# A change to a kernel

A Trainium2 kernel in raw Bass for eight cores. Each change is traced through the code before it is run; then its result is given, and at the end why.

## The inputs

From the reference program:

~~~python
D_MODEL = 1024
BATCH = 32
SEQ = 2048
DEPTH = 1
HEAD_DIM = 64
N_HEADS = D_MODEL // HEAD_DIM
N_HEADS_NA = N_HEADS // 2
N_HEADS_DIL = N_HEADS - N_HEADS_NA
GRID_W = 64
NA_ROWS_MAX = 8
NA_COLS = 16
DIL_PAIRS = ((128, 1), (512, 4), (2048, 16))
ROPE_THETA = 10000.0
N_GROUPS = 4
EXPERTS_PER_GROUP = 8
N_EXPERTS = N_GROUPS * EXPERTS_PER_GROUP
TOP_K_IN_GROUP = 2
D_EXPERT = 512
PLE_DIM = 256
EPS = 1e-6
NEG = -1e30
kernel_name = "hybrid_na_dilated_hiermoe_encoder"
def setup_inputs(seed: int = 0) -> dict:
    key = jax.random.key(seed)
    ks = jax.random.split(key, 23)
    f32 = jnp.float32
    D = D_MODEL
    na_w = N_HEADS_NA * HEAD_DIM
    dil_w = N_HEADS_DIL * HEAD_DIM
    def nrm(k, shape, sc):
        return sc * jax.random.normal(k, shape, f32)
    def gain(k, shape):
        return 1.0 + 0.05 * jax.random.normal(k, shape, f32)
    return {
        "x": nrm(ks[0], (BATCH, SEQ, D), 1.0),
        "p": nrm(ks[1], (DEPTH, BATCH, SEQ, PLE_DIM), 1.0),
        "g_attn": gain(ks[2], (DEPTH, D)),
        "w_qkv": nrm(ks[3], (DEPTH, D, 3 * D), D ** -0.5),
        "q_norm_na": gain(ks[4], (DEPTH, HEAD_DIM)),
        "k_norm_na": gain(ks[5], (DEPTH, HEAD_DIM)),
        "rpb_na": nrm(ks[6], (DEPTH, N_HEADS_NA, 2 * NA_ROWS_MAX - 1, 2 * NA_COLS - 1), 0.5),
        "q_norm_dil": gain(ks[7], (DEPTH, HEAD_DIM)),
        "k_norm_dil": gain(ks[8], (DEPTH, HEAD_DIM)),
        "g_out_na": gain(ks[9], (DEPTH, na_w)),
        "g_out_dil": gain(ks[10], (DEPTH, dil_w)),
        "w_o": nrm(ks[11], (DEPTH, D, D), D ** -0.5),
        "g_ffn": gain(ks[12], (DEPTH, D)),
        "w_router_group": nrm(ks[13], (DEPTH, D, N_GROUPS), D ** -0.5),
        "b_router_group": nrm(ks[14], (DEPTH, N_GROUPS), 0.01),
        "w_router_expert": nrm(ks[15], (DEPTH, N_GROUPS, D, EXPERTS_PER_GROUP), D ** -0.5),
        "b_router_expert": nrm(ks[16], (DEPTH, N_GROUPS, EXPERTS_PER_GROUP), 0.01),
        "w_exp_gate": nrm(ks[17], (DEPTH, N_EXPERTS, D, D_EXPERT), D ** -0.5),
        "w_exp_up": nrm(ks[18], (DEPTH, N_EXPERTS, D, D_EXPERT), D ** -0.5),
        "w_exp_down": nrm(ks[19], (DEPTH, N_EXPERTS, D_EXPERT, D), D_EXPERT ** -0.5),
        "g_ple": gain(ks[20], (DEPTH, D)),
        "w_ple_gate": nrm(ks[21], (DEPTH, D, D), D ** -0.5),
        "w_ple_proj": nrm(ks[22], (DEPTH, PLE_DIM, D), PLE_DIM ** -0.5),
    }
~~~

## The kernel

This version passes the check below. Parts that the changes do not touch are left out, as marked.

~~~python
import contextlib
import numpy as np
import concourse.bass as bass
import concourse.mybir as mybir
from concourse.bass_utils import run_bass_kernel_spmd
F32 = mybir.dt.float32
BF16 = mybir.dt.bfloat16
U8 = mybir.dt.uint8
I32 = mybir.dt.int32
ALU = mybir.AluOpType
AF = mybir.ActivationFunctionType
AX = mybir.AxisListType
S = 2048
D = 1024
NCH = 16
NCORES = 8
EPS = 1e-6
SEM_EPOCH = 12000
class Buf:
    __slots__ = ("name", "last_w", "readers", "excl")
    def __init__(self, name="", excl=False):
        self.name = name
        self.last_w = None
        self.readers = []
        self.excl = excl
# ... lines 26 to 52 left out
def _pop(h):
    top, x = h[0], h.pop()
# ... lines 55 to 69 left out
class Prog:
# ... lines 71 to 74 left out
        self.insts = []
        self.dsems = []
        self.last = {}
# ... lines 78 to 89 left out
    def op(self, eng, fn, reads=(), writes=(), dsem=None, indep=False, extra=()):
        ins = Inst(eng, fn, dsem is not None, dsem)
        deps = {}
        xr = [b for b in reads if b.excl]
        if xr:
            writes = list(writes) + xr
        if indep:
            reads_d, writes_d = (), ()
        else:
            reads_d, writes_d = reads, writes
        for b in reads_d:
            if b.last_w is not None:
                deps[id(b.last_w)] = b.last_w
        for b in writes_d:
            if b.last_w is not None:
                deps[id(b.last_w)] = b.last_w
            for r in b.readers:
                deps[id(r)] = r
        if eng in self.bar_pending:
            self.bar_pending.discard(eng)
            for d in self.bar_deps:
                if d.is_dma or d.eng != eng:
                    deps[id(d)] = d
        for d in extra:
            deps[id(d)] = d
        for d in deps.values():
            if d is ins:
                continue
            ins.odeps.append(d)
            if d.eng == "pe" and eng == "pe" and not d.is_dma and dsem is None:
                continue
            ins.deps.append(d)
            d.need_inc = True
        for b in reads:
            b.readers.append(ins)
        for b in writes:
            b.last_w = ins
            b.readers = []
        self.insts.append(ins)
        if ins.is_dma:
            if not dsem.free:
                self.dmas_since.append(ins)
        else:
            self.last[eng] = ins
        return ins
    def reorder(self, i0):
# ... lines 136 to 141 left out
        for i, x in enumerate(seg):
            if x.is_dma and x.dsem.group:
                grp.setdefault(id(x.dsem), set()).add(i)
        for i, x in enumerate(seg):
            pre = {pos[id(d)] for d in x.odeps if id(d) in pos}
            for d in x.odeps:
                if d.is_dma and d.dsem.group and not d.dsem.free:
                    pre |= grp.get(id(d.dsem), set())
# ... lines 150 to 153 left out
            if x.is_dma:
                if id(x.dsem) in lastd:
                    pre.add(lastd[id(x.dsem)])
                lastd[id(x.dsem)] = i
# ... lines 158 to 160 left out
        base = {"pe": (0.25, 0.0), "act": (0.4, 0.0), "dve": (0.4, 0.0), "pool": (0.4, 0.0), "sp": (0.35, 0.0)}
# ... lines 162 to 211 left out
    def emit(self, stack, final_wait=()):
# ... lines 213 to 236 left out
        for ins in self.insts:
            e = self.E[ins.eng]
            need = {}
            for d in ins.deps:
                key = d.sem
# ... lines 242 to 262 left out
        self.t = stack.enter_context(nc.sbuf_tensor("arena", [128, nbytes], U8))
        self.n = nbytes
        self.top = 0
        self.peak = 0
    def alloc(self, shape, dtype):
        isz = 2 if dtype == BF16 else 4
        n = int(np.prod(shape))
        size = (n * isz + 63) // 64 * 64
        off = self.top
        self.last_off = off
        self.top += size
        self.peak = max(self.peak, self.top)
        assert self.top <= self.n, f"SBUF arena overflow {self.top} > {self.n}"
        ap = self.t[:, off:off + n * isz].bitcast(dtype)
        if len(shape) == 2:
            ap = ap.rearrange("p (a b) -> p a b", a=shape[0])
        elif len(shape) == 3:
            ap = ap.rearrange("p (a b c) -> p a b c", a=shape[0], b=shape[1])
        return ap
def _rope_tables():
    half = 32
# ... lines 284 to 326 left out
def _na_bias_gather_index():
# ... lines 328 to 334 left out
    ri = np.clip(2 * dl + kr - qr + 7, 0, 14) + 0 * c
# ... lines 336 to 347 left out
NE_X = 32
NT_MAX = 256
NWB = 5
QEND = 0.88
def build_program(nseq=4):
    nc = bass.Bass("TRN2", target_bir_lowering=False)
    def din(name, shape):
        return nc.dram_tensor(name, list(shape), F32, kind="ExternalInput").ap()
    x = din("x", [nseq, S, D])
    pin = din("p", [nseq, S, 256])
# ... lines 358 to 371 left out
    c_cos = din("c_cos", [S, 32])
    c_sin = din("c_sin", [S, 32])
# ... lines 374 to 381 left out
    out = nc.dram_tensor("out", [nseq, S, D], F32, kind="ExternalOutput").ap()
    NTOK = nseq * S
# ... lines 384 to 386 left out
    NT = 2 * NTOK // 128 + NE_X
    dXM = nc.dram_tensor("dXM", [NTOK, D], F32).ap()
    dH = nc.dram_tensor("dH", [NTOK, D], BF16).ap()
    dPerm = nc.dram_tensor("dPerm", [NE_X * CAP + 4096, 2], I32).ap()
    dW = [nc.dram_tensor(f"dW{i}", [NE_X, 128, 2048], BF16).ap() for i in range(6)]
    dY = nc.dram_tensor("dY", [2 * NTOK + NE_X * 256, D], F32).ap()
    dHT = nc.dram_tensor("dHT", [NCH, 128, D], BF16).ap()
    dV = nc.dram_tensor("dV", [NCH, 128, 384], BF16).ap()
# ... lines 395 to 397 left out
    dRp = nc.dram_tensor("dRp", [NCH, 128, 256], F32).ap()
    dTbl = nc.dram_tensor("dTbl", [2 * 128, 4], I32).ap()
    P = Prog(nc)
    stack = contextlib.ExitStack()
    ARN = 212736
    ar = Arena(nc, stack, ARN)
    AR0 = nc.sbuf_base - ARN
    ps = [stack.enter_context(nc.psum_tensor(f"ps{i}", [128, 512], F32))[:, :] for i in range(8)]
    bPS = [Buf(f"ps{i}", excl=True) for i in range(8)]
    def op(eng, fn, r=(), w=(), dsem=None, indep=False, extra=(), cost=None):
        x = P.op(eng, fn, r, w, dsem, indep, extra)
        x.cost = cost
        return x
# ... lines 411 to 429 left out
    def ts(eng, o, a, s1, s2, op0, op1, r, w):
        c = 0.25 if eng == "pool" else 0.12 + 0.00062 * fe(o)
        if s2 is None:
# ... lines 433 to 438 left out
    def cp(eng, o, i, r, w):
        if eng == "act":
            op("act", lambda e: e.copy(out=o, in_=i), r, w, cost=0.17 + 0.00083 * fe(o))
        else:
            op(eng, lambda e: e.tensor_copy(out=o, in_=i), r, w, cost=0.14 + 0.00107 * fe(o))
# ... lines 444 to 466 left out
    run = ar.alloc([5, NE_X], F32)
    persist_top = ar.top
# ... lines 469 to 479 left out
    gat, got = (ar.alloc([8], F32) for _ in range(2))
    setup_top = ar.top
    OT = [None, ar.alloc([4, S], BF16)]
    v23_top = ar.top
    V23 = [ar.alloc([NCH, 384], BF16) for _ in range(2)]
    dead_off = ar.top
# ... lines 486 to 513 stand in the diff
    bQK = [[Buf(f"qk{i}_{c}") for c in range(NCH)] for i in range(2)]
    bV = [[Buf(f"v{i}_{c}") for c in range(NCH)] for i in range(2)]
    bV23 = [Buf("v2"), Buf("v3")]
    bHT = [Buf() for _ in range(3)]
    bE = [Buf() for _ in range(3)]
    bPm = [Buf() for _ in range(6)]
    bEB = [Buf(), Buf()]
    bNf, bQb, bRp, bS8, bRb, bHt = ([Buf(), Buf()] for _ in range(6))
    bBt, bSqT, bJ, bL, bRt = (Buf() for _ in range(5))
    bHTf = [Buf() for _ in range(4)]
    bLT = Buf()
    bXT = [Buf() for _ in range(3)]
    bCol = [Buf() for _ in range(6)]
    bOT = [[[Buf() for _ in range(4)] for _ in range(4)] for _ in range(2)]
# ... lines 528 to 530 left out
    bDW, bDH, bPerm = Buf("dW"), Buf("dH"), Buf("perm")
    bDHs = [Buf(), Buf()]
    bXM = [Buf() for _ in range(NCK)]
    bDHT = [Buf() for _ in range(NCH)]
    bDV = [Buf() for _ in range(NCH)]
# ... lines 536 to 548 left out
    sHl = [P.dma_sem(f"hl{i}") for i in range(3)]
# ... lines 550 to 557 left out
    sWi = [P.dma_sem(f"wi{i}", free=True) for i in range(NWB)]
    sSet = [P.dma_sem(f"set{i}") for i in range(8)]
# ... lines 560 to 572 left out
    cp("dve", ident_b, ident_f, [bC], [bC2])
    ts("dve", gain_na[:, 0:256], gain_na[:, 0:256], 0.125, None, ALU.mult, None, [bC], [bC2])
    ts("dve", run[:, 0, :], crow[:, 0:32], float(CAP), None, ALU.mult, None, [bC], [bRun])
    for i in range(2):
        for z in (64, 256):
            op("pool", lambda e, i=i, z=z: e.memset(VT[i][:, :, z:z + 64], 1.0), [], bV[i])
    ncast = [0]
    def cast_part():
        n = ncast[0]
        if n >= 6 * NE_X:
            return
        ncast[0] += 1
        e, m = n // 6, n % 6
        src = (w_eg, w_eu, w_ed)[m // 2][e, :, 2048 * (m % 2):2048 * (m % 2) + 2048]
        op("pool", lambda en: en.dma_start(out=dW[m][e], in_=src), [], [bDW], sCast, True, (P.last["act"],))
# ... lines 588 to 591 left out
    def setup_steps():
        st = []
        ar.top = setup_top
        wf = [ar.alloc([4, 768], F32) for _ in range(2)]
        wb = ar.alloc([8, 768], BF16)
        XB = bV23 + [b for r in bOT[1] for b in r]
        qk1 = QKT[1].rearrange("p a t -> p (a t)")
        cs = qk1[:, 6144:8192].bitcast(F32).rearrange("p (a c j) -> p a c j", a=2, c=NCH)
        gd = sqT.rearrange("p a t -> p (a t)")[:, 0:512].bitcast(F32)
        tb = ar.alloc([NCH, 4, 64], F32).rearrange("p c (m t) j -> p c m t j", m=2)
        assert ar.top <= setup_end
# ... lines 603 to 619 left out
        def rp():
            for t in range(2):
                for m in range(2):
                    for h in range(2):
# ... lines 624 to 628 left out
                        stt(o, cs[:, m], sc, g.unsqueeze(1).to_broadcast([128, NCH, 32]), ALU.mult, ALU.mult,
# ... lines 630 to 656 left out
        ar.top = setup_top
# ... lines 658 to 681 left out
    QA, QB, M0, M1 = 4, 5, 6, 7
    SB = [0, 1]
# ... lines 684 to 686 left out
    def load_wo(g):
        dma("sp", Wo.rearrange("p k n -> p (k n)"), dWo[g], [bDWo[g]], [bWo], sWo_)
    def qkv_steps(s, p, par):
        is_na = p < 2
# ... lines 691 to 729 left out
        def post2(c):
            i = c % 2
            tt("dve", nf[i].rearrange("p (h d) -> p h d", h=8), ps[QA].rearrange("p (h d) -> p h d", h=8),
               s8[i].unsqueeze(2).to_broadcast([128, 8, 64]), ALU.mult, [bPS[QA], bS8[i]], [bNf[i]])
            if is_na:
                tt("dve", qb[i], nf[i], gain_na, ALU.mult, [bNf[i]] + CONST, [bQb[i]])
            else:
                for t in range(2):
                    v = nf[i][:, 256 * t:256 * t + 256].rearrange("p (h u j) -> p h u j", h=4, u=2)
                    b = Bt[:, 256 * t:256 * t + 256].rearrange("p (h u j) -> p h u j", h=4, u=2)
                    for u in range(2):
                        sg = rope[i][:, 1, t, 32 * u:32 * u + 32].unsqueeze(1).to_broadcast([128, 4, 32])
                        tt("dve", b[:, :, u, :], v[:, :, 1 - u, :], sg, ALU.mult, [bNf[i], bRp[i]], [bBt])
                    v4 = nf[i][:, 256 * t:256 * t + 256].rearrange("p (h j) -> p h j", h=4)
                    cg = rope[i][:, 0, t, :].unsqueeze(1).to_broadcast([128, 4, 64])
                    tt("dve", v4, v4, cg, ALU.mult, [bNf[i], bRp[i]], [bNf[i]])
                tt("dve", qb[i], nf[i], Bt, ALU.add, [bNf[i], bBt], [bQb[i]])
        def tr_(c):
            i = c % 2
            pt = ps[QB].bitcast(BF16)[:, 512:1024]
            for j in range(4):
                tr(pt[:, j * 128:(j + 1) * 128], qb[i][:, j * 128:(j + 1) * 128], ident_b, [bQb[i]] + CONST, [bPS[QB]])
            cp("act", QKT[par][:, :, c * 128:(c + 1) * 128], pt.rearrange("p (a t) -> p a t", a=4),
               [bPS[QB]], [bQK[par][c]])
        st = []
# ... lines 755 to 758 left out
        if not is_na:
            st.append(lambda: rload(0))
        for c in range(NCH + 1):
            if c < NCH:
                if p == 0:
                    if c + 2 < NCH:
                        st.append(lambda c=c: xload(c + 2))
                    if c + 1 < NCH:
                        st.append(lambda c=c: norm(c + 1))
                elif c + 2 < NCH:
                    st.append(lambda c=c: hload(c + 2))
                if not is_na and c + 1 < NCH:
# ... lines 771 to 775 left out
            if c < NCH:
                st.append(lambda c=c: post2(c))
        return st
    def v_lhsT(base, c, hl):
        a = base[:, c, :]
        o = 192 * (hl // 2) + 64 * (hl % 2)
        return a[:, o:o + 128]
    def units(p, hl, half):
        groups = []
        if p < 2:
            tiles, touched = [], set()
            for kc in range(NCH):
                for qc in range(8 * half, 8 * half + 8):
# ... lines 789 to 791 left out
            for g0 in range(0, len(tiles), 4):
                g = tiles[g0:g0 + 4]
                its, ms = [], []
                for j, (kc, qc, t) in enumerate(g):
                    if its and its[-1]["kc"] == kc and its[-1]["q"] + its[-1]["n"] == 128 * qc:
                        its[-1]["n"] += 128
                    else:
                        its.append(dict(kc=kc, q=128 * qc, n=128, c0=128 * j))
# ... lines 800 to 803 left out
                for it in its:
                    it["outs"] = []
                    qs = it["q"] - 1024 * half
                    for i in range(it["n"] // 128):
# ... lines 808 to 810 left out
                        o = it["outs"]
# ... lines 812 to 816 left out
                groups.append((its, ms))
# ... lines 818 to 823 left out
        for r in range(16):
            raw.append(dict(pat=2, r=r, kt=0, a=64 * half, b=64 * half + 64, st=16))
        p2 = []
        for r in range(4):
            for kt in range(4):
                a, b = win(kt, 256 * half, 256 * half + 256, 512)
# ... lines 830 to 832 left out
        for kt in range(16):
            a, b = win(kt, 1024 * half, 1024 * half + 1024, 2048)
            if a < b:
                p1.append(dict(pat=0, r=0, kt=kt, a=a, b=b, st=1))
        if half == 1:
# ... lines 838 to 850 left out
        for g in groups:
            ms = []
            for it in g:
# ... lines 854 to 858 left out
                it["outs"] = []
                L = 512 // it["st"]
                base = (1024 // it["st"]) * half
                a, b = it["a"] - base, it["b"] - base
                b0 = a
                while a < b:
                    e = min(b, (a // L + 1) * L)
                    it["outs"].append((a // L, (a % L) * it["st"] + it["r"], it["st"], e - a, it["c0"] + a - b0))
# ... lines 867 to 873 stand in the diff
        allq = bQK[par]
        gctr = attn_ctr
        def eb_load(hl):
            h8 = 4 * (p % 2) + hl
            dma("sp", EB[hl % 2].rearrange("p t f -> p (t f)"), dEB[h8], [bDEB[h8]], [bEB[hl % 2]], sEBl[hl % 2])
        def mk_s(g, n, hl):
            its, ms = g
            pair, sub = hl // 2, hl % 2
            rows = slice(64 * sub, 64 * sub + 64)
            kT = QKT[par][rows, 2 + pair, :]
            qT = QKT[par][rows, pair, :]
            def go():
                bk = SB[n % 2]
                width = 0
                for it in its:
                    o = ps[bk][:, it["c0"]:it["c0"] + it["n"]]
                    if is_na:
                        lk = kT[:, 128 * it["kc"]:128 * it["kc"] + 128]
                        rq = qT[:, it["q"]:it["q"] + it["n"]]
                        rd = [allq[it["kc"]]] + [allq[it["q"] // 128 + i] for i in range(it["n"] // 128)]
                    else:
                        f = it["st"]
                        k3 = kT.rearrange("p (i f) -> p f i", f=f)[:, it["r"], :]
                        q3 = qT.rearrange("p (i f) -> p f i", f=f)[:, it["r"], :]
                        lk = k3[:, 128 * it["kt"]:128 * it["kt"] + 128]
                        rq = q3[:, it["a"]:it["b"]]
                        rd = allq if f > 1 else [allq[it["kt"]]] + [allq[i] for i in range(it["a"] // 128, (it["b"] + 127) // 128)]
                    mm(o, lk, rq, True, True, rd, [bPS[bk]])
                    width = it["c0"] + it["n"]
                e_ = Eb[n % 3]
                act(e_[:, 0:width], ps[bk][:, 0:width], AF.Exp, [bPS[bk]], [bE[n % 3]])
                pm = Pb[n % 6]
                for m in ms:
                    if is_na:
                        c0, ln, t0 = m
                        tt("dve", pm[:, c0:c0 + 128 * ln].rearrange("p (t f) -> p t f", f=128),
                           e_[:, c0:c0 + 128 * ln].rearrange("p (t f) -> p t f", f=128), EB[hl % 2][:, t0:t0 + ln, :],
                           ALU.mult, [bE[n % 3], bEB[hl % 2]], [bPm[n % 6]])
                    else:
                        c0, ln, x0, w = m
                        mk = Mx[:, x0:x0 + w]
                        if ln == 1:
                            tt("dve", pm[:, c0:c0 + w], e_[:, c0:c0 + w], mk, ALU.mult, [bE[n % 3], bTri], [bPm[n % 6]])
                        else:
                            tt("dve", pm[:, c0:c0 + ln * w].rearrange("p (t f) -> p t f", f=w),
                               e_[:, c0:c0 + ln * w].rearrange("p (t f) -> p t f", f=w),
                               mk.unsqueeze(1).to_broadcast([128, ln, w]), ALU.mult, [bE[n % 3], bTri], [bPm[n % 6]])
            return go
        def mk_pv(g, n, hl, seen, left):
            its, _ = g
            def go():
                pm = Pb[n % 6]
                for it in its:
                    if is_na:
                        lv, rv = v_lhsT(VT[par], it["kc"], hl), bV[par][it["kc"]]
                    elif it["pat"] == 0:
                        lv, rv = v_lhsT(VT[par], it["kt"], hl), bV[par][it["kt"]]
                    else:
                        vi = it["pat"] - 1
                        lv = v_lhsT(V23[vi], 4 * it["r"] + it["kt"] if vi == 0 else it["r"], hl)
                        rv = bV23[vi]
                    for (bk, o0, f, n_, c0) in it["outs"]:
                        b = OB[bk]
                        if f == 1:
                            o = ps[b][:, o0:o0 + n_]
                        else:
                            o = ps[b].rearrange("p (i f) -> p f i", f=f)[:, o0 % f, o0 // f:o0 // f + n_]
                        left[bk] -= 1
                        mm(o, lv, pm[:, c0:c0 + n_], bk not in seen, left[bk] == 0, [bPm[n % 6], rv], [bPS[b]])
                        seen.add(bk)
            return go
        def mk_fin(hl, half):
            pair, sub = hl // 2, hl % 2
            gp = 2 * (p % 2) + pair
            def go():
                for bk in range(2):
                    b = OB[bk]
                    ro = slice(64 * sub, 64 * sub + 64)
                    rdn = slice(64 - 64 * sub, 128 - 64 * sub)
                    q4 = 2 * half + bk
                    r_ = rb[bk]
                    act(r_[ro, :], ps[b][rdn, :], AF.Ln, [bPS[b]], [bRb[bk]])
                    act(r_[ro, :], r_[ro, :], AF.Exp, [bRb[bk]], [bRb[bk]], scale=-1.0)
                    tt("dve", OT[group][ro, gp, 512 * q4:512 * q4 + 512], ps[b][ro, :], r_[ro, :], ALU.mult,
                       [bPS[b], bRb[bk]], [bOT[group][gp][q4]])
# ... lines 959 to 983 stand in the diff
            if events[i][0] != cur:
                st.append([])
                cur = events[i][0]
            st[-1].append(events[i][2])
        return [lambda l=l: [f() for f in l] for l in st]
    attn_ctr = [0]
    def v23_load():
        for vi, f in ((0, 4), (1, 16)):
            if vi == 0:
                for kt in range(4):
                    src = dV[4 * kt:4 * kt + 4].rearrange("c p n -> (c p) n").rearrange("(p r) n -> p r n", r=4)
                    dst = V23[0].rearrange("p (r k) n -> p k r n", k=4)[:, kt]
                    dma("sp", dst, src, bDV, [bV23[0], *bHTf, bL, bRt, bLT], sV23[0])
# ... lines 997 to 1010 stand in the diff
                for pr in range(4):
                    mm(ps[sb][:, c4:c4 + 1], sqT[:, pr, 128 * c4:128 * c4 + 128], ones_b[:, 0:1], pr == 0, pr == 3,
                       [bSqT] + CONST, [bPS[sb]])
            act(col[2], ps[sb][:, 0:4], AF.Ln, [bPS[sb]] + CONST, [bCol[2]], scale=1.0 / 512, bias=epsc)
            act(col[2], col[2], AF.Exp, [bCol[2]], [bCol[2]], scale=-0.5)
# ... lines 1016 to 1022 stand in the diff
                xs = X[:, 512 * db:512 * db + 512]
                stt(xs, ps[m], col[2][:, c % 4:c % 4 + 1], xs, ALU.mult, ALU.add, [bPS[m], bCol[2], bXT[c % 3]], [bXT[c % 3]])
            dma("sp", dst[c], X, [bXT[c % 3]], [bXM[s * NCH + c]], sXs[c % 3])
        def ffn_a(c):
            i = c % 2
            X = XT[c % 3]
            cl = col[3 + i][:, 0:1]
            act(junk, X, AF.Square, [bXT[c % 3]], [bJ, bCol[3 + i]], accum_out=cl)
            rsqrt(cl, 1, bCol[3 + i], 1.0 / D)
            stt(htmp[i], X, cl, g_ffn_bc, ALU.mult, ALU.mult, [bXT[c % 3], bCol[3 + i]] + CONST, [bHt[i]])
# ... lines 1033 to 1049 stand in the diff
            for t in range(4):
                tr(ps[b0 + 1][:, 36 * t:36 * t + 36], LgT[0:36, 128 * t:128 * t + 128], ident_f[0:36, 0:36],
                   [bLT] + CONST, [bPS[b0 + 1]])
            tt("dve", Lg, ps[b0 + 1][:, 0:144].rearrange("p (t j) -> p t j", j=36),
               brow.unsqueeze(1).to_broadcast([128, 4, 36]), ALU.add, [bPS[b0 + 1]] + CONST, [bL])
        for c in chunks:
            if c == chunks[0]:
                st.append(lambda c=c: (load(c), load(c + 1)))
            if c % 4 == 0:
                st.append(lambda c=c: stat(c // 4))
            st.append(lambda c=c: ((load(c + 2) if c + 2 <= chunks[-1] else None), wo(c)))
            if g == 1:
                st.append(lambda c=c: ffn_a(c))
# ... lines 1063 to 1071 stand in the diff
        L = Lg
        def b3(ap2, n):
            return ap2.unsqueeze(2).to_broadcast([128, 4, n])
        def one_first(o, v, m, n):
            tt("dve", o, v, b3(m, n), ALU.is_equal, rd, wr)
            t = R[9][:, :, 0:n]
            tt("dve", t, o, crow[:, 256:256 + n].unsqueeze(1).to_broadcast([128, 4, n]), ALU.mult, rd, wr)
# ... lines 1079 to 1118 left out
        c0 = 4 * G
        w1 = tokw[:, 0, c0:c0 + 4, 1].bitcast(F32)
        wrw = wr + [bWts[G]]
# ... lines 1122 to 1124 left out
        tt("dve", w2, e21, w1, ALU.mult, rd + [bWts[G]], wrw)
        for g in range(4):
            gb = b3(goh[:, :, g], 8)
            tt("dve", rA[0][:, :, 8 * g:8 * g + 8], oh1, gb, ALU.mult, rd, wr)
            tt("dve", rA[1][:, :, 8 * g:8 * g + 8], oh2, gb, ALU.mult, rd, wr)
        tt("dve", rO, rA[0], rA[1], ALU.add, rd, wr)
        Of = rO.rearrange("p c e -> p (c e)")
        mm(ps[M1][:, 0:128], tri, Of, True, True, rd + [bTri], [bPS[M1]])
        mm(ps[M1][:, 128:256], ones_b, Of, True, True, rd, [bPS[M1]])
        tot = ps[M1][:, 128:256].rearrange("p (c e) -> p c e", e=NE_X)
        for c in range(4):
            tt("dve", run[:, c + 1, :], run[:, c, :], tot[:, c, :], ALU.add, [bRun, bPS[M1]], [bRun])
        tt("dve", rk[0], ps[M1][:, 0:128].rearrange("p (c e) -> p c e", e=NE_X), run[:, 0:4, :], ALU.add,
           [bRun, bPS[M1]], wr)
        for k in range(2):
            tt("dve", rk[1], rk[0], rA[k], ALU.mult, rd, wr)
            red(posE[:, k, c0:c0 + 4], rk[1], ALU.add, rd, [bPos])
        cp("dve", posI[:, :, c0:c0 + 4], posE[:, :, c0:c0 + 4], [bPos], [bPosS[G]])
        cp("dve", run[:, 0, :], run[:, 4, :], [bRun], [bRun])
        for k in range(2):
            for c in range(4):
                cc = c0 + c
                op("pool", lambda e, k=k, cc=cc: e.indirect_dma_start(
                    out=dPerm[:, :], out_offset=bass.IndirectOffsetOnAxis(ap=posI[:, k, cc:cc + 1], axis=0),
                    in_=tokw[:, k, cc, :], in_offset=None), [bPosS[G], bWts[G]] + CONST, [], sSc, False,
                   (stmp["zero"],))
    def merge(streams):
        prog = []
        for i, (l, a, b) in enumerate(streams):
            for j in range(len(l)):
                prog.append((a + (b - a) * (j + 0.5) / len(l), i, j))
        for _, i, j in sorted(prog):
            streams[i][0][j]()
# ... lines 1158 to 1164 left out
    def setup_phase():
# ... lines 1166 to 1169 left out
        cnt = ar.alloc([NE_X], F32)
        T = ar.alloc([NE_X], F32)
        big = ar.alloc([NE_X, RPE], F32)
        stt(cnt, eid, -float(CAP), run[:, 0, :], ALU.mult, ALU.add, rd, wr)
        tt("dve", big, cnt.unsqueeze(2).to_broadcast([128, NE_X, RPE]),
           crow[:, 32:32 + RPE].unsqueeze(1).to_broadcast([128, NE_X, RPE]), ALU.is_gt, rd, wr)
        red(T, big, ALU.add, rd, wr)
        ts("dve", T, T, 1.0, None, ALU.max, None, rd, wr)
        E = [ar.alloc([NE_X], F32) for _ in range(2)]
        cp("dve", E[0], T, rd, wr)
        cur = 0
        for sh in (1, 2, 4, 8, 16):
            a, b = E[cur], E[1 - cur]
            cp("dve", b[:, 0:sh], a[:, 0:sh], rd, wr)
# ... lines 1184 to 1188 left out
        cmp = ar.alloc([2, NE_X], F32)
        cmpm = ar.alloc([2, NE_X], F32)
        tmp = ar.alloc([2, NE_X], F32)
# ... lines 1192 to 1194 left out
        Eb = Ec.unsqueeze(1).to_broadcast([128, 2, NE_X])
        tt("dve", cmp, jc.unsqueeze(2).to_broadcast([128, 2, NE_X]), Eb, ALU.is_ge, rd, wr)
        tt("dve", cmpm, jm.unsqueeze(2).to_broadcast([128, 2, NE_X]), Eb, ALU.is_ge, rd, wr)
        def lookup(o, c3, rowvec):
            tt("dve", tmp, c3, rowvec.unsqueeze(1).to_broadcast([128, 2, NE_X]), ALU.mult, rd, wr)
            red(o, tmp, ALU.add, rd, wr)
        ej, ejm, it, row, tf = (ar.alloc([2], F32) for _ in range(5))
# ... lines 1202 to 1209 left out
        cp("dve", rowI, row, rd, [bRow])
# ... lines 1211 to 1213 left out
        scat = [i for i in P.insts if i.dsem is sSc]
# ... lines 1215 to 1228 left out
        ts("dve", tb[:, :, 1], tf, float(NWB - 1), None, ALU.add, None, rd, wr)
        lookup(tf, cmp, crow[:, 192:224])
        ts("dve", tb[:, :, 2], tf, 2048.0 * (NWB - 1), None, ALU.add, None, rd, wr)
        lookup(tf, cmp, crow[:, 224:256])
        cp("dve", tb[:, :, 3], tf, rd, wr)
        cp("dve", tbi, tb, rd, wr)
# ... lines 1235 to 1237 left out
        for k in range(2):
# ... lines 1239 to 1242 left out
            cp("dve", pf[0:n, 0, :], pg[k][0:n, :, 0], [bpg[k]], [rt])
            cp("dve", pf[0:n, 1, :], pg[k][0:n, :, 1].bitcast(F32), [bpg[k]], [rt])
# ... lines 1245 to 1247 left out
            cp("dve", dstI[:, 128 * k:128 * k + n], tk, [bPS[2 * k]], [bPermI])
# ... lines 1249 to 1254 left out
            cp("dve", permI[:, 128 * k:128 * k + n], g1[:, 0:n], [rt], [bPermI])
            cp("dve", slotw[:, 128 * k:128 * k + n], ps[2 * k + 1][:, 0:n], [bPS[2 * k + 1]], [bPermI])
        return Bv
    def own(name, a, b):
        ar.alloc([a, b], BF16)
        t = nc.alloc_sbuf_tensor_at(name, [128, a * b], BF16, offset=AR0 + ar.last_off)
        return t[:, :].rearrange("p (a b) -> p a b", a=a)
    def expert_phase(W, bW0, mid):
# ... lines 1263 to 1281 left out
        def t_(j):
# ... lines 1283 to 1285 left out
            cp("act", hGT[j % 2], pT.rearrange("p (k t) -> p k t", k=8), [bPS[0]], [bHt[j % 2]])
# ... lines 1287 to 1299 left out
        def wmm(o, lhsT, j, k, st, sp, r, w, extra=()):
            def fn(e):
                if j not in regs:
                    for jo in list(regs):
# ... lines 1304 to 1306 left out
                    v = nc.values_load(tblI[0:1, 4 * j + 3:4 * j + 4], engines=[e.engine], min_val=0,
                                       max_val=2048 * (NWB - 1), skip_runtime_bounds_check_because=WHY)
                    regs[j] = (v, temps("PE", i0, nc.next_id(), True))
                i0 = nc.next_id()
                bi = e.matmul(o, lhsT=lhsT, rhs=W[k // 4][:, bass.ds(regs[j][0] + (k % 4) * 512, 512)], start=st, stop=sp)
                made = temps("PE", i0, nc.next_id(), False)
                free(e, made[-1:])
                regs[j][1].extend(made[:-1])
# ... lines 1315 to 1321 stand in the diff
            h = hGT[j % 2]
            for k in range(8):
                wmm(ps[pg][:, :], h[:, k, :], j, k, k == 0, k == 7, [bHt[j % 2], bTbl], [bPS[pg]], ex)
                ex = ()
            for k in range(8):
                wmm(ps[pu][:, :], h[:, k, :], j, 8 + k, k == 0, k == 7, [bHt[j % 2]], [bPS[pu]])
            act(sl[j % 2], ps[pg][:, :], AF.Silu, [bPS[pg]], [bSl[j % 2]])
            stt(av[j % 2], ps[pu][:, :], slotw[:, j:j + 1], sl[j % 2], ALU.mult, ALU.mult,
                [bPS[pu], bSl[j % 2], bPermI], [bAv[j % 2]])
        def ta(j):
# ... lines 1332 to 1334 left out
            cp("act", aT[j % 2], pA[:, 0:512].rearrange("p (k t) -> p k t", k=4), [bPS[1]], [bAt[j % 2]])
        def dn(j):
            y = Yt[j % 3]
            for db in range(2):
                b = 6 + db
                for f in range(4):
                    ex = ()
                    if db == 0 and f == 0 and j - (NWB - 1) in wdma[1]:
                        ex = (wdma[1][j - (NWB - 1)],)
                    dlast[j] = wmm(ps[b][:, :], aT[j % 2][:, f, :], j, 16 + 2 * f + db, f == 0, f == 3,
                                   [bAt[j % 2]], [bPS[b]], ex)
                cp("dve", y[:, db * 512:(db + 1) * 512], ps[b][:, :], [bPS[b]], [bYt[j % 3]])
            scatter(dY[:, :], y, dstI[:, j:j + 1], [bYt[j % 3], bPermI], [bYd[j % 3]], sY[j % 3])
        def wload(j):
            st = {}
            for m in range(6):
                def fn(e, m=m):
                    i0 = nc.next_id()
                    if m == 0:
                        st["v"] = [nc.values_load(tblI[0:1, 4 * j + i:4 * j + i + 1], engines=[e.engine], min_val=0,
                                                  max_val=mx, skip_runtime_bounds_check_because=WHY)
                                   for i, mx in ((0, 1), (1, 31), (2, 2048 * (NWB - 1)))]
                        st["t"] = []
                    v = st["v"]
                    bi = e.dma_start(out=W[m][:, bass.ds(v[2], 2048)],
                                     in_=dW[m][bass.ds(v[1], 1), :, :].rearrange("o p f -> (o p) f"), cond=v[0])
# ... lines 1361 to 1383 left out
    def final_phase(Wpg, Wpp, bWp):
# ... lines 1385 to 1425 left out
        def hrow(c):
            cp("act", h3[c % 2], XM[c % NX], [bXl[c % NX]], [bH3[c % 2]])
        def trans(c):
# ... lines 1429 to 1432 left out
            cp("act", h3T[n], pt.rearrange("p (k t) -> p k t", k=8), [bPS[n]], [bH3T[n]])
# ... lines 1434 to 1437 left out
            cp("act", pTb[n], p2[:, 0:256].rearrange("p (k t) -> p k t", k=2), [bPS[2 + n]], [bPTb[n]])
        def gate(c, db):
            n = c % 2
            pg, pp = 4 + db, 6 + db
            for k in range(2):
                mm(ps[pp][:, :], pTb[n][:, k, :], Wpp[:, k, db * 512:(db + 1) * 512], k == 0, k == 1,
                   [bPTb[n], bWp], [bPS[pp]])
            for k in range(8):
                mm(ps[pg][:, :], h3T[n][:, k, :], Wpg[:, k, db * 512:(db + 1) * 512], k == 0, k == 7,
                   [bH3T[n], bWp], [bPS[pg]])
        def outp(c, db):
            o = ost[c % 3]
            cs = slice(db * 512, (db + 1) * 512)
            act(sg[db], ps[4 + db][:, :], AF.Sigmoid, [bPS[4 + db], bSq[c % 4]], [bSg[db]], scale=sq[c % 4])
            tt("dve", sg[db], ps[6 + db][:, :], sg[db], ALU.mult, [bPS[6 + db], bSg[db]], [bSg[db]])
            tt("dve", o[:, cs], sg[db], XM[c % NX][:, cs], ALU.add, [bSg[db], bXl[c % NX]], [bOs[c % 3]])
# ... lines 1454 to 1481 left out
    cp("dve", tokw[:, 0, :, 0], tokF, [bXT[0]], [bC2])
    ts("dve", tokw[:, 1, :, 0], tokF, float(NTOK), None, ALU.add, None, [bXT[0]], [bC2])
    setup, late = setup_steps()
    iS = len(P.insts)
    merge([(qkv_steps(0, 0, 0), 0.0, 1.0), (setup, 0.0, 0.95)])
    P.reorder(iS)
    P.barrier()
# ... lines 1489 to 1500 stand in the diff
                q.append(lambda t=t: load_wp((t + 2) % 4))
            streams.append((q, 0.0, QEND))
        if p == 2:
            load_wo(0)
            streams.append((wo_steps(s, 0, list(range(16))), 0.0, 0.95))
        elif p < 2 and s > 0:
            if p == 0:
                load_wo(1)
# ... lines 1509 to 1536 stand in the diff
    permI = ar.alloc([256], I32)
    dstI = ar.alloc([256], I32)
    slotw = ar.alloc([256], F32)
    tblI = ar.alloc([NT_MAX * 4], I32)
    g_bc3 = ar.alloc([D], F32)
    Wpg = ar.alloc([8, D], BF16)
    Wpp = ar.alloc([2, D], BF16)
    bWp = Buf("wple")
    bG3 = Buf("g3")
    mark_c = ar.top
# ... lines 1547 to 1553 left out
    def mid(j):
        if j == 3:
            dma("pool", Wpp, w_pp.rearrange("(k p) n -> p k n", p=128), [], [bWp], sWp, True)
# ... lines 1557 to 1560 left out
        if 0 <= k < 8 and (j - 11) % 4 == 0:
            ts("dve", Wpg[:, k, :], wpt[k % 2], gpl[:, k:k + 1], None, ALU.mult, None, [bWt[k % 2], bGp], [bWp])
    expert_phase(W6, bW0, mid)
    assert ar.top <= dead_off
    P.barrier()
    ar.top = mark_c
    iC = len(P.insts)
    final_phase(Wpg, Wpp, bWp)
    P.reorder(iC)
    fw = finals
    P.emit(stack, final_wait=fw)
    build_program.info = dict(ninst=len(P.insts), nwait=P.nwait, nsem=P.nsem, sbuf_peak=ar.peak)
    return nc
def _host_inputs(inp, nseq_per_core, ncores):
    f32 = lambda a: np.ascontiguousarray(np.asarray(a, dtype=np.float32))
    cos, sin = _rope_tables()
    ri, ci = _na_bias_gather_index()
    rpb = np.asarray(inp["rpb_na"], dtype=np.float32)[0]
    biasg = rpb[:, ri, ci].reshape(8, 128, 7 * 128)
# ... lines 1580 to 1601 left out
    cpz[:, :, 0] = (2 * nseq_per_core * S + 128 * (np.arange(128) // 4))[:, None] + np.arange(128)[None, :]
    cp2 = np.zeros((128, 32, 2), np.float32)
    cp2[:, :, 0] = 2 * nseq_per_core * S + 4096 + np.arange(4096).reshape(128, 32)
# ... lines 1605 to 1614 left out
    crow[0, 128:160] = step(lambda e: min(e + NWB - 1, 31))
    crow[0, 160:192] = step(lambda e: 1.0 if e <= 32 - NWB else 0.0)
    crow[0, 192:224] = step(lambda e: 2048 * ((e + NWB - 1) % NWB))
    crow[0, 224:256] = step(lambda e: 2048 * (e % NWB))
# ... lines 1619 to 1665 left out
def kernel(**inputs):
    B = np.asarray(inputs["x"]).shape[0]
    nseq = B // NCORES
    nc = build_program(nseq=nseq)
    maps = _host_inputs(inputs, nseq, NCORES)
    res = run_bass_kernel_spmd(nc, maps, core_ids=list(range(NCORES)))
    outs = [np.asarray(r["out"], dtype=np.float32) for r in res.results]
    return np.concatenate(outs, axis=0)
~~~

## The check

Each version is built for the chip and then run in the instruction-level simulator with its race detector on. The run must end, and the outputs must be finite and agree with the reference within bounds. A version can fail by a data race, a semaphore race, a deadlock, NaN or inf, wrong values, a read of memory that it has not written, or a refusal by the build. The simulator fills memory that was never written with NaN and refuses most reads of bytes that still belong to an earlier tile.

## Change 1, to the kernel above

~~~diff
--- before.py
+++ after.py
@@ -486,28 +486,30 @@
     OT[0] = ar.alloc([4, S], BF16)
     setup_end = ar.top
     Wp = ar.alloc([8, 768], BF16)
-    QKT = [ar.alloc([4, S], BF16) for _ in range(2)]
-    VT = [ar.alloc([NCH, 384], BF16) for _ in range(2)]
     hT = [ar.alloc([8, 128], BF16) for _ in range(3)]
-    Eb = [ar.alloc([512], BF16) for _ in range(3)]
-    Pb = [ar.alloc([512], BF16) for _ in range(6)]
     EB = [ar.alloc([NT_NA, 128], BF16) for _ in range(2)]
     nf = [ar.alloc([512], F32) for _ in range(2)]
     Bt = ar.alloc([512], F32)
     qb = [ar.alloc([512], BF16) for _ in range(2)]
     rope = [ar.alloc([2, 2, 64], F32) for _ in range(2)]
     s8 = [ar.alloc([8], F32) for _ in range(2)]
+    late_off = ar.top
+    QK1, VT1 = ar.alloc([4, S], BF16), ar.alloc([NCH, 384], BF16)
+    Eb = [ar.alloc([512], BF16) for _ in range(3)]
+    Pb = [ar.alloc([512], BF16) for _ in range(6)]
     rb = [ar.alloc([512], F32) for _ in range(2)]
+    last_off = ar.top
+    QKT = [ar.alloc([4, S], BF16), QK1]
+    VT = [ar.alloc([NCH, 384], BF16), VT1]
     mainA_top = ar.top
-    ar.top = v23_top
-    hTf = ar.alloc([8, 512], F32)
-    Lg = ar.alloc([4, 36], F32)
-    LgT = ar.alloc([512], F32)
-    rtmp = ar.alloc([10, 4, 8], F32)
-    rA = [ar.alloc([4, NE_X], F32) for _ in range(2)]
-    rO = ar.alloc([4, NE_X], BF16)
-    rk = [ar.alloc([4, NE_X], F32) for _ in range(2)]
-    assert ar.top <= dead_off
+    def rt_set(top, lim):
+        ar.top = top
+        r = (ar.alloc([8, 512], F32), ar.alloc([4, 36], F32), ar.alloc([512], F32), ar.alloc([10, 4, 8], F32),
+             [ar.alloc([4, NE_X], F32) for _ in range(2)], ar.alloc([4, NE_X], BF16),
+             [ar.alloc([4, NE_X], F32) for _ in range(2)])
+        assert ar.top <= lim
+        return r
+    RT = [rt_set(v23_top, dead_off), rt_set(last_off, mainA_top)]
     ar.top = mainA_top
     bC, bTri, bC2 = Buf("consts"), Buf("tri"), Buf("consts2")
     bWp, bWo = Buf("wp"), Buf("wo")
@@ -867,7 +869,7 @@
                     a = e
             res.append((g, ms))
         return res
-    def attn_steps(s, p, par):
+    def attn_steps(s, p, par, by_half=False):
         group = p // 2
         is_na = p < 2
         st = []
@@ -959,25 +961,25 @@
             return go
         events = []
         base = 0
-        for hl in range(4):
-            for half in range(2):
-                gs = units(p, hl, half)
-                ng = len(gs)
-                left = {0: 0, 1: 0}
-                for its, _ in gs:
-                    for it in its:
-                        for o in it["outs"]:
-                            left[o[0]] += 1
-                seen = set()
-                if is_na and half == 0:
-                    events.append((base - 8, 0, lambda hl=hl: eb_load(hl)))
-                for i, g in enumerate(gs):
-                    n = gctr[0]
-                    gctr[0] += 1
-                    events.append((base + i, 1, mk_s(g, n, hl)))
-                    events.append((base + 4 + (i * (ng - 2)) // ng, 2, mk_pv(g, n, hl, seen, left)))
-                events.append((base + 4 + ((ng - 1) * (ng - 2)) // ng, 3, mk_fin(hl, half)))
-                base += ng
+        for hl, half in ([(h, f) for f in range(2) for h in range(4)] if by_half else
+                         [(h, f) for h in range(4) for f in range(2)]):
+            gs = units(p, hl, half)
+            ng = len(gs)
+            left = {0: 0, 1: 0}
+            for its, _ in gs:
+                for it in its:
+                    for o in it["outs"]:
+                        left[o[0]] += 1
+            seen = set()
+            if is_na and half == 0:
+                events.append((base - 8, 0, lambda hl=hl: eb_load(hl)))
+            for i, g in enumerate(gs):
+                n = gctr[0]
+                gctr[0] += 1
+                events.append((base + i, 1, mk_s(g, n, hl)))
+                events.append((base + 4 + (i * (ng - 2)) // ng, 2, mk_pv(g, n, hl, seen, left)))
+            events.append((base + 4 + ((ng - 1) * (ng - 2)) // ng, 3, mk_fin(hl, half)))
+            base += ng
         order = sorted(range(len(events)), key=lambda i: (events[i][0], events[i][1], i))
         cur = None
         for i in order:
@@ -997,14 +999,16 @@
             else:
                 src = dV.rearrange("c p n -> (c p) n").rearrange("(p r) n -> p r n", r=16)
                 dma("sp", V23[1], src, bDV, [bV23[1], *bHTf, bL, bRt, bLT], sV23[1])
-    def wo_steps(s, g, chunks, tail=False):
+    def wo_steps(s, g, chunks, tail=0):
         st = []
+        hTf, Lg, LgT = RT[1 if tail else 0][0:3]
+        bFree = bQK[0] + bV[0] if tail else []
         src = x[s].rearrange("(c p) d -> c p d", p=128) if g == 0 else dXM[s * S:(s + 1) * S].rearrange("(c p) d -> c p d", p=128)
         dst = dXM[s * S:(s + 1) * S].rearrange("(c p) d -> c p d", p=128)
         def load(c):
             dma("sp", XT[c % 3], src[c], [bXM[s * NCH + c]] if g else [], [bXT[c % 3]], sXl_[c % 3])
         def stat(q4):
-            sb = SB[0] if tail else M0
+            sb = SB[0] if tail == 2 else M0
             for pr in range(4):
                 act(sqT[:, pr, :], OT[g][:, pr, 512 * q4:512 * q4 + 512], AF.Square, [bOT[g][pr][q4]], [bSqT])
             for c4 in range(4):
@@ -1016,7 +1020,7 @@
         def wo(c):
             X = XT[c % 3]
             for db in range(2):
-                m = (2 * (c % 2) + db) if tail else M0 + db
+                m = (2 * (c % 2) + db) if tail == 2 else M0 + db
                 for pr in range(4):
                     mm(ps[m], OT[g][:, pr, 128 * c:128 * c + 128], Wo[:, pr, 512 * db:512 * db + 512], pr == 0, pr == 3,
                        [bOT[g][pr][c // 4], bWo], [bPS[m]])
@@ -1033,17 +1037,17 @@
             dma("pool", dH[s * S + c * 128:s * S + (c + 1) * 128, :], htmp[i], [bHt[i]], [bDHs[i]], sDh[i])
         def ffn_b(c):
             i = c % 2
-            b0 = (QA + 2 * i) if tail else M0
+            b0 = (QA + 2 * i) if tail == 2 else (QA if tail else M0)
             for k in range(8):
                 m = b0 + k // 4
                 tr(ps[m][:, (k % 4) * 128:(k % 4 + 1) * 128], htmp[i][:, k * 128:(k + 1) * 128], ident_f,
                    [bHt[i]] + CONST, [bPS[m]])
             q, o = c % 4, slice((c % 4) * 128, (c % 4) * 128 + 128)
-            cp("act", hTf[:, 0:4, o], ps[b0].rearrange("p (k t) -> p k t", k=4), [bPS[b0]], [bHTf[q]])
-            cp("dve", hTf[:, 4:8, o], ps[b0 + 1].rearrange("p (k t) -> p k t", k=4), [bPS[b0 + 1]], [bHTf[q]])
+            cp("act", hTf[:, 0:4, o], ps[b0].rearrange("p (k t) -> p k t", k=4), [bPS[b0]], [bHTf[q]] + bFree)
+            cp("dve", hTf[:, 4:8, o], ps[b0 + 1].rearrange("p (k t) -> p k t", k=4), [bPS[b0 + 1]], [bHTf[q]] + bFree)
         def ffn_c(c):
             i = c % 2
-            b0 = (QA + 2 * i) if tail else M0
+            b0 = (QA + 2 * i) if tail == 2 else (QA if tail else M0)
             for k in range(8):
                 mm(ps[b0][0:36, :], Wr[:, k, :], hTf[:, k, :], k == 0, k == 7, bHTf + CONST, [bPS[b0]])
             cp("act", LgT[0:36, :], ps[b0][0:36, :], [bPS[b0]], [bLT])
@@ -1063,9 +1067,10 @@
                 st.append(lambda c=c: ffn_b(c))
                 if c % 4 == 3:
                     st.append(lambda c=c: ffn_c(c))
-                    st.append(lambda c=c: route(s * 4 + c // 4))
+                    st.append(lambda c=c: route(s * 4 + c // 4, 1 if tail else 0))
         return st
-    def route(G):
+    def route(G, ri):
+        Lg, _, rtmp, rA, rO, rk = RT[ri][1:]
         R = [rtmp[:, i, :, :] for i in range(10)]
         rd = [bL, bRt] + CONST
         wr = [bRt]
@@ -1315,7 +1320,7 @@
                 return bi
             return op("pe", fn, r, w, None, False, extra)
         def gu(j):
-            ex = [bW0[6 * j + 5]] if j < NWB else []
+            ex = [max((bW0[j, m] for m in range(6)), key=P.insts.index)] if j < NWB else []
             if j - (NWB - 1) in wdma[0]:
                 ex.append(wdma[0][j - (NWB - 1)])
             pg, pu = 2 + j % 2, 4 + j % 2
@@ -1489,12 +1494,37 @@
     iA = len(P.insts)
     load_wp(1)
     nslot = 4 * nseq
+    W6 = [nc.alloc_sbuf_tensor_at(f"wx{m}", [128, NWB * 2048], BF16, offset=AR0 + dead_off + NWB * 4096 * m)
+          for m in range(6)]
+    assert dead_off + NWB * 24576 <= ARN
+    par1 = (nslot - 1) % 2
+    assert par1 == 1
+    dead = [[bWp] + bHT + bEB + bNf + [bBt] + bQb + bRp + bS8, bQK[1] + bV[1] + bE + bPm + bRb,
+            bQK[0] + bV[0] + bHTf + [bL, bLT, bRt]]
+    for i in range(4):
+        dead[0] += bOT[0][i]
+    pieces = [(e, m) for e in range(NWB) for m in range(6)]
+    def zone(q):
+        t = dead_off + NWB * 4096 * q[1] + 4096 * q[0] + 4096
+        return (t > late_off) + (t > last_off)
+    pieces.sort(key=zone)
+    n0, n1 = (sum(zone(q) <= z for q in pieces) for z in (0, 1))
+    bW0 = {}
+    def prefill():
+        e, m = pieces[len(bW0)]
+        dd = {}
+        for b in sum(dead[0:zone((e, m)) + 1], []):
+            for d in ([b.last_w] if b.last_w is not None else []) + b.readers:
+                dd[id(d)] = d
+        bW0[e, m] = op("sp", lambda en: en.dma_start(out=W6[m][:, 2048 * e:2048 * e + 2048], in_=dW[m][e]),
+                       [bDW], [Buf()], sWi[e], False, list(dd.values()) + [P.last["act"]])
     for t in range(nslot):
         s, p = t // 4, t % 4
         streams = []
         if p >= 2:
             v23_load()
-        streams.append((attn_steps(s, p, t % 2), 0.0, 1.0))
+        last = t == nslot - 1
+        streams.append((attn_steps(s, p, t % 2, last), 0.0, 1.0))
         if t + 1 < nslot:
             q = qkv_steps((t + 1) // 4, (t + 1) % 4, (t + 1) % 2)
             if t + 2 < nslot:
@@ -1509,28 +1539,18 @@
             streams.append((wo_steps(s - 1, 1, list(range(8 * p, 8 * p + 8))), 0.0, 0.95))
         if t == 0:
             streams.append((late, 0.0, 0.6))
+        if last:
+            while ncast[0] < 6 * NE_X:
+                cast_part()
+            load_wo(1)
+            streams.append((wo_steps(s, 1, list(range(8)), 1), 0.52, 1.0))
+            streams.append(([prefill] * n0, 0.3, 1.0))
         ncp = -(-6 * NE_X // (nslot - 1))
         streams.append(([cast_part] * ncp, 0.0, 1.0))
         merge(streams)
-    while ncast[0] < 6 * NE_X:
-        cast_part()
-    load_wo(1)
-    dead = [bWp] + bQK[0] + bQK[1] + bV[0] + bV[1] + bHT + bE + bPm + bEB + bNf + [bBt] + bQb + bRp + bS8 + bRb
-    for i in range(4):
-        dead += bOT[0][i]
-    dd = {}
-    for b in dead:
-        for d in ([b.last_w] if b.last_w is not None else []) + b.readers:
-            dd[id(d)] = d
-    W6 = [nc.alloc_sbuf_tensor_at(f"wx{m}", [128, NWB * 2048], BF16, offset=AR0 + dead_off + NWB * 4096 * m)
-          for m in range(6)]
-    assert dead_off + NWB * 24576 <= ARN
-    bW0 = []
-    def prefill():
-        e, m = len(bW0) // 6, len(bW0) % 6
-        bW0.append(op("sp", lambda en: en.dma_start(out=W6[m][:, 2048 * e:2048 * e + 2048], in_=dW[m][e]),
-                      [bDW], [Buf()], sWi[e], False, list(dd.values()) + [P.last["act"]]))
-    merge([(wo_steps(nseq - 1, 1, list(range(16)), True), 0.0, 1.0), ([prefill] * (6 * NWB), 0.0, 0.9)])
+    merge([(wo_steps(nseq - 1, 1, list(range(8, 16)), 2), 0.0, 1.0), ([prefill] * (n1 - n0), 0.0, 0.8)])
+    while len(bW0) < 6 * NWB:
+        prefill()
     P.reorder(iA)
     P.barrier()
     ar.top = persist_top
~~~

### Trace

1. Hunks in order.
   - Arena: QKT[1]/VT[1], Eb, Pb and rb move after `late_off`. QKT[0]/VT[0] become last, after `last_off`. `RT` holds two sets of router scratch.
   - `attn_steps` gets `by_half`, which makes the half the outer loop.
   - `wo_steps`: `tail` is 0, 1 or 2 and selects scratch and banks. hTf copies also write `bFree`.
   - `route` takes `ri`.
   - `gu` waits on the latest of six pieces of `bW0`, now a dict.
   - Main loop: W6, `dead`, `zone` and `prefill` are defined before it. The last slot gains `load_wo(1)`, wo for chunks 0-7 and `n0` prefills.
   - After the loop: chunks 8-15 with `n1 - n0` prefills, then the rest.

2. Space. RT[1] starts at `last_off`. It takes hTf 16384, Lg 576, LgT 2048, rtmp 1280, rA 1024, rO 256 and rk 1024, together 22592. QKT[0] + VT[0] is 16384 + 12288 = 28672, so the assert holds. The set of main tensors is only permuted, so `mainA_top` is as before. RT[0] is the old placement. `RT[ri][1:]` has six members for six names, and `RT[...][0:3]` gives hTf, Lg, LgT.

3. Is QKT[0]/VT[0] dead while RT[1] is written? With nseq = 4, nslot = 16 and t = 15 has par 1. Slot 14 (par 0) was the last reader, and qkv traced in slot 14 wrote par 1. The hTf copies write `[bHTf[q]] + bFree` with `bFree = bQK[0] + bV[0]`, so they depend on every reader of both. Lg, LgT, rtmp and the others lie over VT[0] and do not name bV[0]. LgT is written from ps[b0], whose matmuls read all of `bHTf`, that is, copies that waited for bV[0]. Lg follows through the transposes of LgT. Route operations read `bL` or follow `bRt`. The chain holds through reordering, because each link is a recorded dependence.

4. Does V23 still get protected? `v23_load` at t = 15 writes bHTf, bL, bRt and bLT, so it waits for the last RT[0] users. The last slot then uses RT[1], so V23 can be read during its wo work. Both sets share the Buf names, which adds waits and removes none.

5. Trace order of the last slot: can `stat(0)` be recorded before the half-0 finishers? That would bind it to an old bOT writer and give wrong values. `units` is partly left out, so the group counts cannot be formed exactly. With ng groups per unit and equal halves, the last half-0 finisher sits at 3·ng + 4 + ((ng-1)(ng-2))//ng.
   - For ng = 10 that is 41 of 82 steps, fraction (41 + 0.5)/82 = 0.506.
   - The wo list has 1 + 2 + 8 + 16 + 4 = 31 steps, so stat(0) is at 0.52 + 0.48·1.5/31 = 0.543.
   - If half 0 had 11 groups and half 1 had 10, the finisher is index 45 of 86, fraction 0.529, still before 0.543.
   
   A larger ng moves the finisher nearer to 0.5. stat(1) comes later and reads q4 = 1, also half 0. Only a markedly unequal split would break this, and the printed unit windows are symmetric in form. gp 0,1 of OT[1] come from slot 14 and gp 2,3 from slot 15.

6. by_half itself: `left` and `seen` are made anew for each (hl, half) and passed into the closures. mk_fin writes by hl and half. `eb_load` applies only when `is_na`. The next unit's first matmul on banks OB depends on the finisher through the exclusive bPS. Closed.

7. PSUM banks in slot 15. Attention holds SB = 0,1 and OB. wo and stat with tail 1 use M0 + db = 6,7. ffn_b and ffn_c use QA, QA+1 = 4,5, free because no qkv runs at t = 15. route uses M1 = 7. Each access names its bPS, and excl turns reads into writes, so two engines on one bank are ordered, as the Trainium skill's PSUM page requires by bank and quadrant. With tail 2 the banks equal the old tail.

8. load_wo(1) at t = 15: its write of bWo waits for slot 14's wo matmuls. `dXM` rows were written by slot 14 and bXM carries that. Chunks 0-7 load up to 7 by `c + 2 <= chunks[-1]`; the tail starts with load(8), load(9) into XT[2] and XT[0], ordered by bXT. route(12), route(13) precede 14 and 15, chained by bRun.

9. Prefill zones. The piece end is `dead_off + 20480·m + 4096·e + 4096`. If NT_NA is 7, as the 7·128 bias width suggests, late_off is dead_off + 48768 and last_off is dead_off + 90752.
   - m = 0,1 and (0,2) end at 45056 at most: zone 0, n0 = 11.
   - (1,2), ending at 49152, through (1,4), ending at 90112: zone 1, n1 = 22.
   - (2,4), ending at 94208, and the remaining seven: zone 2.
   
   For other NT_NA the formula still classifies by end byte.
   Zone 0 covers OT[0], Wp, hT, EB, nf, Bt, qb, rope and s8. All are in dead[0] and none is used in slot 15: dilated attention reads no EB, and wo of group 0 ran whole in slot 14.
   Zone 1 adds bQK[1], bV[1], bE, bPm and bRb, taken after attention is traced.
   A piece straddling a border is in the later zone and takes all earlier lists.

10. RT[1] is live through the tail and lies in zone 2. Could a zone-2 load overwrite it? The tail merge issues exactly `n1 - n0` pieces, all ending at or below last_off. The rest are traced after the merge, and dead[2] holds bHTf, bL, bLT, bRt, bQK[0], bV[0]. Printed readers of RT[1] name one of these: the Of matmuls use `rd`, `red(posE...)` uses `rd`, and the LgT transposes use bLT. The scatters read posI and tokw only. Lines 1079 to 1118 are left out. Closed on the printed lines.

11. dW contents. `cast_part` is drained before the first prefill; ncp = 13 and 15·13 = 195 ≥ 192, so the drain is already empty. The prefill reads bDW, whose last writer is the last cast. Whether sCast is a group semaphore is not printed, but no cast is issued afterwards, so the full count stands for all of them. No write of dW follows.

12. Semaphore sWi[e]: six DMAs share it, spread over zones. The skill's DMA page warns that an intermediate count does not say which DMA landed. The only printed wait is in gu, on `max(..., key=P.insts.index)`, the last of the six. `reorder` keeps same-semaphore order through `lastd`, and gu is traced after `P.reorder(iA)`, so the wait is for 6·16 = 96. Expert 1, for instance, has pieces in zones 0, 1 and 2, and the maximum is its zone-2 piece. The old rule "m = 5 is last" is no longer needed.

13. Deadlock: a prefill on sp waits for casts and for earlier operations, all traced before it. The recorded dependences point backwards. For a prefill's wait, group expansion could close a cycle only if a group member depended, directly or through other instructions, on a prefill. Zone 0's owners have no later DMAs, and cast extras are older act operations. No cycle appears.

14. Names: W6 is allocated at explicit addresses from AR0, fixed earlier. `e, m` are locals of each prefill call, so the lambda binds correctly. The while loop completes 30 pieces. Use of `bW0` in left-out lines of expert_phase cannot be tested.

15. Weighing. No fault follows from the printed lines. The riskiest new access is RT[1] over QKT[0]/VT[0] and under W6; it is closed by `[bHTf[q]] + bFree` on entry, and by dead[2] with the final while loop on exit. The remaining doubts are the 0.52 start against unseen group counts and left-out uses of bW0. The forecast is a pass.

Verdict before the run: it passes the check (chance of passing: 86 in 100).

### Result

The version passed the check. It also gave the right result on a Trainium2 chip.

## Why change 1 passed

A near version produced NaN or inf:

~~~text
NonfiniteError: arena has 31 nan elements, 0.189208984375%
~~~

From that version to this one (the hunks that bear on the fault; 3 others are left out):

~~~diff
--- before.py
+++ after.py
@@ -496,19 +495,20 @@
     s8 = [ar.alloc([8], F32) for _ in range(2)]
     late_off = ar.top
-    QKT.append(ar.alloc([4, S], BF16))
-    VT.append(ar.alloc([NCH, 384], BF16))
+    QK1, VT1 = ar.alloc([4, S], BF16), ar.alloc([NCH, 384], BF16)
     Eb = [ar.alloc([512], BF16) for _ in range(3)]
     Pb = [ar.alloc([512], BF16) for _ in range(6)]
     rb = [ar.alloc([512], F32) for _ in range(2)]
+    last_off = ar.top
+    QKT = [ar.alloc([4, S], BF16), QK1]
+    VT = [ar.alloc([NCH, 384], BF16), VT1]
     mainA_top = ar.top
-    ar.top = v23_top
-    hTf = ar.alloc([8, 512], F32)
-    Lg = ar.alloc([4, 36], F32)
-    LgT = ar.alloc([512], F32)
-    rtmp = ar.alloc([10, 4, 8], F32)
-    rA = [ar.alloc([4, NE_X], F32) for _ in range(2)]
-    rO = ar.alloc([4, NE_X], BF16)
-    rk = [ar.alloc([4, NE_X], F32) for _ in range(2)]
-    assert ar.top <= dead_off
+    def rt_set(top, lim):
+        ar.top = top
+        r = (ar.alloc([8, 512], F32), ar.alloc([4, 36], F32), ar.alloc([512], F32), ar.alloc([10, 4, 8], F32),
+             [ar.alloc([4, NE_X], F32) for _ in range(2)], ar.alloc([4, NE_X], BF16),
+             [ar.alloc([4, NE_X], F32) for _ in range(2)])
+        assert ar.top <= lim
+        return r
+    RT = [rt_set(v23_top, dead_off), rt_set(last_off, mainA_top)]
     ar.top = mainA_top
     bC, bTri, bC2 = Buf("consts"), Buf("tri"), Buf("consts2")
@@ -1002,4 +1002,6 @@
     def wo_steps(s, g, chunks, tail=0):
         st = []
+        hTf, Lg, LgT = RT[1 if tail else 0][0:3]
+        bFree = bQK[0] + bV[0] if tail else []
         src = x[s].rearrange("(c p) d -> c p d", p=128) if g == 0 else dXM[s * S:(s + 1) * S].rearrange("(c p) d -> c p d", p=128)
         dst = dXM[s * S:(s + 1) * S].rearrange("(c p) d -> c p d", p=128)
@@ -1042,6 +1044,6 @@
                    [bHt[i]] + CONST, [bPS[m]])
             q, o = c % 4, slice((c % 4) * 128, (c % 4) * 128 + 128)
-            cp("act", hTf[:, 0:4, o], ps[b0].rearrange("p (k t) -> p k t", k=4), [bPS[b0]], [bHTf[q]])
-            cp("dve", hTf[:, 4:8, o], ps[b0 + 1].rearrange("p (k t) -> p k t", k=4), [bPS[b0 + 1]], [bHTf[q]])
+            cp("act", hTf[:, 0:4, o], ps[b0].rearrange("p (k t) -> p k t", k=4), [bPS[b0]], [bHTf[q]] + bFree)
+            cp("dve", hTf[:, 4:8, o], ps[b0 + 1].rearrange("p (k t) -> p k t", k=4), [bPS[b0 + 1]], [bHTf[q]] + bFree)
         def ffn_c(c):
             i = c % 2
@@ -1066,7 +1068,8 @@
                 if c % 4 == 3:
                     st.append(lambda c=c: ffn_c(c))
-                    st.append(lambda c=c: route(s * 4 + c // 4))
+                    st.append(lambda c=c: route(s * 4 + c // 4, 1 if tail else 0))
         return st
-    def route(G):
+    def route(G, ri):
+        Lg, _, rtmp, rA, rO, rk = RT[ri][1:]
         R = [rtmp[:, i, :, :] for i in range(10)]
         rd = [bL, bRt] + CONST
~~~

Moving the first eight group-1 chunks into the last slot could most easily have broken `V23`. That slot is dilated attention, and `mk_pv` reads `V23` for patterns 1 and 2. The near version kept its only `hTf`, `Lg`, `LgT` and route scratch at `v23_top`, over those bytes. `ffn_b` named only `bHTf[q]`, not `bV23`, so `v23_load` waited for earlier scratch users but nothing held later scratch writes behind the attention reads. `hTf` is 16384 bytes: all 12288 of `V23[0]` and 4096 of `V23[1]`. F32 bytes read as BF16 can be NaN.

The message fits: 31 is 0.189208984375% of 16384, which is 128 by 128, the size of a `v_lhsT` operand. It names no instruction, so the exact pair is likely, not shown.

Here `RT[1 if tail else 0]` takes the tail scratch to `rt_set(last_off, mainA_top)`, over `QKT[0]` and `VT[0]`, whose last readers are in slot 14. `+ bFree` makes the first writes wait for them, and `dead[2]` with the final `while` keeps W6 pieces off until the scratch is done. In the kernel before the change, group-1 work ran in `p < 2` slots or after all attention. The deciding rule, that a dependence exists only through named Bufs, `extra` or a barrier, comes from the code.

The trace in hindsight. The forecast was right. Step 4 decided it: the last slot uses `RT[1]`, so `V23` stays readable, which is the hazard the near version hit. Steps 2, 3, 9 and 10 close the new home: scratch 22592 of 28672 bytes, `n1` 22, eight pieces left. Step 5 rested on group counts that are left out, steps 7, 10 and 13 partly on left-out lines (`OB`, route, reorder), and step 9 on `NT_NA` being 7. The pass settles, for this input and order, the doubt about the 0.52 start and about left-out uses of `bW0`.

To carry over. When work is moved into a phase that overlaps other work, check every scratch buffer it writes against what lives at the same bytes in that phase, and that the writes name the Bufs of that occupant or follow its users through a chain of dependences, `extra` or a barrier, since separate Buf names for aliased bytes order nothing by themselves.
